# A change to a kernel

A Trainium2 kernel in raw Bass. Each change is traced through the code before it is run; then its result is given, and at the end why.

## The inputs

From the reference program:

~~~python
D_MODEL = 1024
BATCH = 1
SEQ = 512
DEPTH = 1
GRID_W = 64
CTX_LEN = 256
NORM_EPS = 1e-6
N_MOD = 6
NA_HEADS = 16
NA_HEAD_DIM = 64
NA_WIDTH = NA_HEADS * NA_HEAD_DIM
NA_KH = 8
NA_KW = 16
ROPE_BASE = 10000.0
SSD_WIDTH = 2 * D_MODEL
SSD_HEAD_DIM = 64
SSD_HEADS = SSD_WIDTH // SSD_HEAD_DIM
SSD_GROUPS = 4
SSD_STATE = 128
SSD_CONV = 5
SSD_CHUNK = 128
SSD_XBC = SSD_WIDTH + 2 * SSD_GROUPS * SSD_STATE
N_EXPERTS = 16
EXPERT_FF = 2048
EC_CAPACITY_FACTOR = 2
IN_COLS = 3 * NA_WIDTH + SSD_WIDTH + SSD_XBC + 2 * SSD_HEADS + 2 * D_MODEL
DEPTH_2 = 2
HEAD_DIM = 64
N_HEADS = D_MODEL // HEAD_DIM
N_HEADS_A = N_HEADS // 4
N_HEADS_B = N_HEADS // 4
N_HEADS_C = N_HEADS - N_HEADS_A - N_HEADS_B
WIDTH_A = N_HEADS_A * HEAD_DIM
WIDTH_B = N_HEADS_B * HEAD_DIM
WIDTH_C = N_HEADS_C * HEAD_DIM
DIFF_DIM = HEAD_DIM // 2
ROPE_THETA = 500000.0
ROPE_FRACTION = 4
Q_BLOCK = 128
MOBA_BLOCK = 256
MOBA_TOPK = 3
MOBA_Q_CHUNK = 32
SW_BLOCK = 128
CONV_WIDTH = 3
EPS = 1e-6
def setup_inputs(seed=0):
    out = dict(first_inputs(seed))
    for name, value in second_inputs(seed + 1).items():
        if name != "x":
            out[name + "_2"] = value
    return out
def setup_inputs(seed=0):
    import zlib
    import numpy as np
    out = dict(_drawn_inputs(seed))
    spreads = {}
    factors = {'norm_post_ffn': 7.358,
     'na_rpb': 8.0,
     'ssd_d_skip': 3.347,
     'g_mix_2': 3.477,
     'lambda_k1_2': 4.677,
     'lambda_q2_2': 3.232,
     'lambda_k2_2': 3.15,
     'g_diff_2': 5.768,
     'g_ffn_2': 3.087,
     'conv_b_2': 5.911,
     'g_final_2': 2.839}
    for name, (base, spread) in spreads.items():
        noise = np.random.default_rng([zlib.crc32(name.encode()), seed]).standard_normal(out[name].shape)
        drawn = base * np.exp(spread * noise) if base else spread * noise
        out[name] = jnp.asarray(drawn.astype(out[name].dtype))
    for name, factor in factors.items():
        out[name] = (out[name] * factor).astype(out[name].dtype)
    return out
~~~

## The kernel

This version passes the check below. Parts that the changes do not touch are left out, as marked.

~~~python
import itertools
import math
import numpy as np
import concourse.bass as bass
from concourse import mybir
from contextlib import ExitStack
F32 = mybir.dt.float32
I32 = mybir.dt.int32
ALU = mybir.AluOpType
ACT = mybir.ActivationFunctionType
AX = mybir.AxisListType
EPS = 1e-6
NEG = -1e30
MAGIC = 12582912.0
WSLOT = 2048
# ... lines 16 to 18 left out
    parts, at, n = [], {}, 0
# ... lines 20 to 22 left out
        at[name] = (n, n + a.shape[1])
# ... lines 24 to 26 left out
        at[group] = (sum(b - a for g, (a, b) in at.items() if len(g) == 1), n)
# ... lines 28 to 62 left out
class Marks:
    def __init__(self):
        self.at, self.count, self.final = {}, {}, False
    def restart(self):
        self.count, self.final = {}, True
    def up(self, sem, *keys, by=1):
        v = self.count.get(id(sem), 0) + by
        self.count[id(sem)] = v
        for k in keys:
            assert self.at.setdefault(k, (sem, v)) == (sem, v), k
        return sem, by
# ... lines 74 to 87 left out
class Pool:
    def __init__(self, bufs):
        self.bufs, self.place = bufs, {}
# ... lines 91 to 93 left out
    def take(self, key, among=None):
        free = [k for k in among or range(len(self.bufs)) if k not in self.held]
        k = min(free, key=lambda k: self.taken.get(k, k - 100))
        self.n += 1
        before, self.taken[k], self.user[k], self.place[key] = self.user.get(k), self.n, key, k
        return self.bufs[k], before
# ... lines 100 to 102 left out
        for key in keys:
# ... lines 104 to 106 left out
    def of(self, key):
        return self.bufs[self.place.get(key, 0)]
# ... lines 109 to 139 left out
def build(nc, A, out):
    ctx = ExitStack()
    with ctx:
# ... lines 143 to 145 left out
        def S(name):
            if name not in sems:
                sems[name] = ctx.enter_context(nc.semaphore(name))
            return sems[name]
        M = Marks()
        up, at, now, mark = M.up, M.get, M.now, M.mark
        def sb(a, n):
            return arena[:, a:a + n]
# ... lines 154 to 159 left out
        def dram(name, shape):
            return nc.dram_tensor(name, shape, F32, kind="Internal").ap()
# ... lines 162 to 179 left out
        NW = 5
        WR = place(NW * WSLOT)
# ... lines 182 to 187 left out
        BASE = top[0]
# ... lines 189 to 197 left out
        def ring(bufs):
            rings.append(Pool(bufs))
            return rings[-1]
        W = ring([WR[:, i * WSLOT:(i + 1) * WSLOT] for i in range(NW)])
        slots = list(range(NW))
        def sp_block(sp, key, nk, n, src):
            buf, before = W.take(key, slots)
            if before:
                sp.wait_ge(*at("wfree", before))
            sp.dma_start(r3(buf[:, 0:nk * n], n), src).then_inc(*up(S(f"w_in{W.place[key]}"), ("wfull", key), by=16))
        def sp_cols(sp, nm, src, rows, c0, n, r0=0):
            step = WSLOT // n
# ... lines 210 to 213 left out
        def wt(nm, kt, n):
            step = WSLOT // n
            return W.of((nm, kt // step))[:, (kt % step) * n:(kt % step + 1) * n]
# ... lines 217 to 223 left out
        def pe_gemm(pe, nm, nkt, n, outs, stat, mov, pool, done):
            step = WSLOT // n
            for idx, i in enumerate(outs):
                b = open_bank(pe, (nm, i), pool)
                for kt in range(nkt):
                    if idx == 0 and kt % step == 0:
                        pe.wait_ge(*at("wfull", (nm, kt // step)))
# ... lines 231 to 234 left out
                    if idx == len(outs) - 1 and (kt % step == step - 1 or kt == nkt - 1):
                        keys.append(("wfree", (nm, kt // step)))
# ... lines 237 to 306 left out
        def act_tile_sums(act, nm, X, i, junk, halves=(0, 1)):
            for h in halves:
                act.wait_ge(*at("X", nm, i, h))
                act_half_square(act, X[:, i, HALF[h]], junk, col(xsum[h], i), ("xs", nm, i, h))
# ... lines 311 to 316 left out
        def dve_tile_rows(dve, nm, X, i, xn):
            dve_tile_root(dve, nm, i)
            dve.tensor_scalar(xn[:, i, 0:512], X[:, i, 0:512], rx[:, i:i + 1], None, ALU.mult).then_inc(*up(S("dve_xn"), ("xn", nm, i, 0)))
        def act_tile_rows(act, nm, X, i, xn):
            act.wait_ge(*at("rx", nm, i))
            act.activation(xn[:, i, 512:1024], X[:, i, 512:1024], ACT.Copy, bias=0.0, scale=rx[:, i:i + 1]).then_inc(*up(S("act_xn"), ("xn", nm, i, 1)))
        def pe_tile_turn(pe, nm, i, xn, pools):
            for h in range(2):
                key = (nm, "T", i, h)
                b = open_bank(pe, key, pools[h])
                pe.wait_ge(*at("xn", nm, i, h))
                for c in range(4):
                    t = pe.transpose(b[:, c * 128:(c + 1) * 128], xn[:, i, h * 512 + c * 128:h * 512 + (c + 1) * 128], ident)
# ... lines 330 to 352 left out
        xT = A["x"].rearrange("a (t p) d -> p (a t) d", p=128)
        HT = r3(sb(BASE, 6144), 768)
        PB = BASE + 6144
# ... lines 356 to 359 left out
        xn = r3(sb(S0 + 6144, 6144), 1024)
# ... lines 361 to 365 left out
        bc1 = lambda ap: ap.rearrange("a n -> (a n)").partition_broadcast(128)
# ... lines 367 to 376 left out
        gamD = dram("gam_scratch", [2, 1024])
# ... lines 378 to 380 left out
        def pe_ada_product(pe, chunk, half):
            a = ("ada", chunk, half)
            b = open_bank(pe, a, PALL)
            for kt in range(8):
                if kt % 4 == 0:
                    pe.wait_ge(*at("wfull", (a, kt // 4)))
                g = kt % 3
                mm = pe.matmul(b[32 * g:32 * g + 32, :], cv3[:, kt, :], wt(a, kt, 512), start=kt < 3, stop=kt > 4)
                if kt % 4 == 3:
                    mm.then_inc(*up(S("pe_ada"), ("wfree", (a, kt // 4)), ("full", a) if kt == 7 else ("half", a)))
# ... lines 391 to 411 left out
        xn_x, xn_c = xn[:, 0:4, :], xn[:, 4:6, :]
        ssq_of = {"x": (ssq1[:, 0:4], rs1[:, 0:4]), "c": (ssq1[:, 4:6], rs1[:, 4:6])}
        def pe_turned_x(pe, half):
            for j in range(4 * half, 4 * half + 4):
                if j == 0:
                    for i in range(4):
                        pe.wait_ge(*at("xn", "x", i))
                pe_turn(pe, ("HT", "x", j), PALL, [xn_x[:, i, j * 128:(j + 1) * 128] for i in range(4)], "pe_turn")
        def pe_turned_c(pe, half):
            for jp in (2 * half, 2 * half + 1):
                if jp == 0:
                    for i in range(2):
                        pe.wait_ge(*at("xn", "c", i))
# ... lines 425 to 443 left out
        def sp_vec(sp, groups, key):
            for col, r, ap, n in vec_src:
                if col in groups:
                    sp.dma_start(stage[r:r + n, col * 128:(col + 1) * 128], ap).then_inc(*up(S(f"vec_in{groups[0]}"), by=16))
            mark(key, S(f"vec_in{groups[0]}"))
        def sp_start(sp):
            sp_vec(sp, (0,), ("vec", 0))
            sp.dma_start(consts, csrc).then_inc(*up(S("consts_in"), ("consts",), by=16))
# ... lines 452 to 464 left out
        def act_scaled(act, nm, i, src, dst):
            act.activation(dst, src, ACT.Copy, bias=0.0, scale=ssq_of[nm][0][:, i:i + 1]).then_inc(*up(S("act_xn"), ("xn", nm, i)))
        def act_start(act):
            for i in range(4):
                act.dma_start(xin[:, i, :], xT[:, i, :]).then_inc(*up(S(f"x_in{i}"), ("x_in", i), by=16))
            act.dma_start(cin, A["ctx"].rearrange("a (t p) d -> p (a t) d", p=128)).then_inc(*up(S("c_in"), ("c_in",), by=16))
# ... lines 471 to 475 left out
            for i in (0, 1):
                act.wait_ge(*at("x_in", i))
# ... lines 478 to 501 left out
        def dve_scaled(dve, nm, i, src, dst):
            dve.tensor_scalar(dst, src, ssq_of[nm][0][:, i:i + 1], None, ALU.mult).then_inc(*up(S("dve_xn"), ("xn", nm, i)))
# ... lines 504 to 507 left out
        def dve_start(dve):
            dve_vec(dve, 0)
            for i in (2, 3):
                dve.wait_ge(*at("x_in", i))
# ... lines 512 to 561 left out
        yD = dram("yT_scratch", [128, 16, 512])
        acsD = dram("acs_scratch", [64, 512])
        rp = dram("rpb_copies", [16, 59640])
        cursor = [S0]
        def bufs(n, w):
# ... lines 567 to 569 left out
        xs0 = bufs(1, 3072)[0]
        pads1 = ring(bufs(2, 776))
        acc1 = bufs(1, 772)[0]
        xsF = [bufs(1, 768)[0], spare[:, 0:768]]
        bt0 = bufs(1, 768)[0]
        zs0 = bufs(1, 2048)[0]
        FREE = cursor[0]
        BF = r3(bufs(1, 3072)[0], 768)
        CF = r3(bufs(1, 2048)[0], 512)
        BT2 = [r3(x_, 128) for x_ in [bt0] + bufs(1, 768)]
        xs2 = [r3(x_, 512) for x_ in [xs0] + bufs(1, 3072)]
        hf, hb = (r3(x_, 512) for x_ in bufs(2, 2048))
        zs2 = [r3(x_, 512) for x_ in [zs0] + bufs(1, 2048)]
        yTb = bufs(2, 512)
        RB = bufs(3, 512)
        ER = bufs(3, 512)
        ADB = ER + [RB[1]]
        XD = bufs(4, 512)
        TY = bufs(3, 512)
        early = bufs(1, 128)[0]
        dt, acs, eac, wst, cdec = bufs(5, 384)
        rows64 = bufs(1, 160)[0]
# ... lines 592 to 605 left out
        def pe_ada_rest(pe):
            for k in range(9):
# ... lines 608 to 611 left out
                elif k:
# ... lines 613 to 618 left out
        def dve_ada_rest(dve):
            for k in range(9):
# ... lines 621 to 625 left out
                elif k:
# ... lines 627 to 635 left out
        def act_ada_rest(act):
# ... lines 637 to 639 left out
            for chunk, half in ADA_REST[4:]:
# ... lines 641 to 644 left out
                act.dma_start(ADB[2][0:1, :], A["b_ada"][:, c0:c0 + 512]).then_inc(*up(S("grow_in"), by=16))
                act.dma_start(ADB[3][0:1, :], nrm[:, half * 512:half * 512 + 512]).then_inc(*up(S("grow_in"), ("grow", chunk, half), by=16))
                act.wait_ge(*at("gam_row", chunk, half))
                before = ("gam", chunk, half)
                act.dma_start(gamD[gi:gi + 1, half * 512:half * 512 + 512], ADB[2][0:1, :]).then_inc(*up(S("gam_out"), before, by=16))
                yield
        def pe_conv(pe, nm, i, pool):
            for part, a, z in ((1, 0, 512), (2, 512, 768)):
                b = open_bank(pe, (nm, i, part), pool)
                for kt in range(8):
                    if i == 0 and part == 1 and kt % 4 == 0:
                        pe.wait_ge(*at("wfull", (nm, kt // 4)))
# ... lines 657 to 660 left out
                if i == 3 and part == 2:
                    keys += [("wfree", (nm, 0)), ("wfree", (nm, 1))]
# ... lines 663 to 697 left out
        def sp_bc(sp):
            for nm, c0, _ in BC:
                sp_cols(sp, nm, A["w_in"], 1024, c0, 512)
                W.hold((nm, 0), (nm, 1))
                yield from idle(4)
                W.let((nm, 0), (nm, 1))
# ... lines 704 to 719 left out
        def act_ssd_rows(act):
            wait_all(act, START_END)
            for d, ap in ((dtb[:, 0:32], A["ssd_dt_bias_fwd"]), (dtb[:, 32:64], A["ssd_dt_bias_bwd"]),
                          (nA[:, 0:32], A["ssd_a_log_fwd"]), (nA[:, 32:64], A["ssd_a_log_bwd"]), (dsk, A["ssd_d_skip"])):
                act.dma_start(d, bc1(ap)).then_inc(*up(S("rows_in"), by=16))
            mark(("rows",), S("rows_in"))
            for r in range(8):
                act.dma_start(bass.AP(rp.tensor, 7455 * r, [[59640, 16], [465, 16], [1, 465]]),
                              bass.AP(A["na_rpb"].tensor, 0, [[465, 16], [0, 16], [1, 465]])).then_inc(*up(S("rpb_out"), by=16))
            mark(("rpb",), S("rpb_out"))
        def dve_ssd_pads(dve):
            wait_all(dve, START_END)
            for p_ in pads1.bufs:
# ... lines 733 to 739 left out
        def pe_dt(pe):
            b = open_bank(pe, "dt", PALL)
            pe.wait_ge(*at("wfull", ("dt", 0)))
            w = r3(W.of(("dt", 0))[:, 0:512], 64)
# ... lines 744 to 746 left out
            mm.then_inc(*up(S("pe_dt"), ("full", "dt"), ("wfree", ("dt", 0))))
# ... lines 748 to 759 left out
        def act_dt(act):
# ... lines 761 to 778 left out
            act.dma_start(acsD, acT).then_inc(*up(S("acs_out"), ("acD",), by=16))
# ... lines 780 to 915 left out
        def first_xd(e, u):
            if u == 0:
                e.wait_ge(*at("full", "atot"))
            elif u == 1:
# ... lines 920 to 990 left out
        def load_rows(act, g, n):
# ... lines 992 to 1005 left out
            for d in range(2):
                act.dma_start(r3(rows_of(k, d), 128), acsD[32 * d + h0:32 * d + h0 + 4, c * 128:(c + 1) * 128].partition_broadcast(128)).then_inc(
                    *up(S(f"rb_in{k % 4}"), *([("rb", g, n)] if d else []), by=16))
# ... lines 1009 to 1027 left out
        def act_chunks(act, g):
# ... lines 1029 to 1038 left out
            for n in range(10):
# ... lines 1040 to 1043 left out
                elif n == 6:
# ... lines 1045 to 1066 left out
        def act_finish(act, g, part):
            for i in (2 * part, 2 * part + 1):
                key, t = ("fin", g, i), 4 * g + i
                act.wait_ge(*at("full", key))
                if t > 1:
                    act.wait_ge(*at("yD", t - 2))
# ... lines 1073 to 1079 stand in the diff
            act.wait_ge(*now(S("act_uu")))
            act_first_guess(act, ("ssd", g), ssy, small[:, 0:4], 512.0)
        def dve_scale_z(dve, g):
            zs = zs2[g % 2]
            dve_rstd(dve, ("ssd", g), ssy, small[:, 0:4], 512.0)
            for c in range(4):
# ... lines 1086 to 1141 left out
        def dve_second(dve, g, n):
# ... lines 1143 to 1145 left out
            for d in range(2):
# ... lines 1147 to 1152 left out
                elif d == 0:
# ... lines 1154 to 1273 left out
        def act_att_2(act, J):
# ... lines 1275 to 1288 left out
            def outs(i, u):
# ... lines 1290 to 1295 left out
                elif u.last and p % 2:
# ... lines 1297 to 1383 left out
        def pe_rope_proj(pe, nm, i, src, key, pool):
            b = open_bank(pe, (key, "raw"), pool)
            if i == 0:
                pe.wait_ge(*at("wfull", (nm, 0)))
# ... lines 1388 to 1398 left out
        def dve_rope(dve, key, tmp, sin, half, dests, before=()):
# ... lines 1400 to 1412 left out
        SB = PB + 9408
# ... lines 1414 to 1418 left out
        dcon = sb(o, 1024); o += 1024
        dsrc = con_load("d", dcon)
# ... lines 1421 to 1434 left out
        ntab = [[sb(o + 1024 * c + 512 * e, 512) for e in range(2)] for c in range(2)]; o += 2048
        assert o <= 53200, o
        o = SB + 5120
        mix = r3(sb(o + 4096, 2048), 1024)
        moe = r3(sb(o + 6144, 4096), 1024)
# ... lines 1440 to 1446 stand in the diff
        def place_cols(ap, qt):
            return edges(ap) if qt == 0 else by_cols(ap)[:, :, 56 - 16 * qt:72 - 16 * qt]
        def block_cols(ap, qt):
            ap = ap[:, 128 * qt:128 * qt + 128]
            return r3(ap, 16) if qt else ap.rearrange("p (r a b) -> p r a b", a=2, b=8)
        class Near:
# ... lines 1453 to 1494 left out
            def pool_tables(self, pool, i):
                if i % 4 == 3 and i < 31:
                    pool_near_edge(pool, i // 4 + 1)
                elif i % 4 == 0 and i:
                    pool_near_mid(pool, i // 4)
        NEAR = Near()
        def act_near_raw(act, p):
            for c in range(2):
# ... lines 1503 to 1505 left out
                act.dma_start(r3(braw[c], 32), src).then_inc(*up(S("near_in"), by=16))
# ... lines 1507 to 1537 left out
        def pe_na_qk(pe, n, pool):
            for r in range(4):
                nm, i = ("qk"[r // 2], n), r % 2
                mm = pe_rope_proj(pe, nm, i, HT, ("na", n, r), pool)
                mm.then_inc(*up(S("pe_qk"), ("full", (("na", n, r), "raw")), *([("wfree", (nm, 0))] if r == 1 else [])))
                if r > 1:
# ... lines 1544 to 1546 left out
                    mm.then_inc(*up(S("pe_qk"), ("full", ("kc", n, i)), *([("wfree", (nm, 0))] if r == 3 else [])))
# ... lines 1548 to 1571 left out
        def wait_all(e, keys):
            for k in keys:
                e.wait_ge(*at(*k))
# ... lines 1575 to 1604 left out
        def dve_na_qk(dve, n, after=None):
            if n == 0:
                wait_all(dve, SET0)
                dve.wait_ge(*at("dcon"))
            for r in range(4):
                if r:
                    dve_na_rope(dve, n, r - 1)
                elif after is not None:
# ... lines 1613 to 1624 left out
        def pool_na_qk(pool, n):
            if n == 0:
                wait_all(pool, SET0)
                pool.wait_ge(*at("dcon"))
# ... lines 1629 to 1662 left out
        def act_branch_ssd(act):
            for half in range(2):
                for n, _ in enumerate(act_gates(act, "s", half)):
                    if half == 0 and n == 2:
                        wait_all(act, [*ROWS_END, ("full", ("s2", "na", last_unit(NEAR.units, 2), 1)), ("roped", ("na", 3, 3)), ("full", ("o2", "na", 3))])
                        for a, z, part in yT_parts:
                            act.dma_start(part, yD[:, a:z, :]).then_inc(*up(S("yT_in"), by=16))
# ... lines 1670 to 1716 left out
                    pool.wait_ge(*at("gated", "n", half, i))
                    pool.tensor_tensor(uT[:, t, :], uT[:, t, :], tmpE[t % 2], ALU.add).then_inc(*up(S("pool_u"), ("uT", t)))
        X = r3(sb(BASE, 4096), 1024)
        HTm = r3(sb(SB + 11264, 4096), 512)
        HT2 = r3(sb(PB, 4096), 512)
# ... lines 1722 to 1727 stand in the diff
        gam1 = sb(BASE + 4096, 1024)
        def pe_out1(pe):
            for j in range(8):
                pe.wait_ge(*at("uT", j))
            def banks_of(i):
# ... lines 1733 to 1735 left out
            for i in range(4):
# ... lines 1737 to 1740 left out
                if i:
                    pe_tile_turn(pe, "r1", i - 1, h2, banks_of(i - 1))
                if i > 1:
                    pe_logits(pe, i - 2, banks_of(i - 2))
            pe_logits(pe, 2, banks_of(2))
            pe_tile_turn(pe, "r1", 3, h2, banks_of(3))
# ... lines 1747 to 1756 stand in the diff
            act.wait_ge(*at("wr0"))
            act.wait_ge(*at("eps"))
            act.preload_act_table_set(LNEXP)
            for i in range(4):
                for h in range(2):
                    act.wait_ge(*at("full", (("wo1", h), i)))
                    act_branch_half(act, "r1", h, i, PS.of((("wo1", h), i)), junk2)
                if i:
# ... lines 1765 to 1770 stand in the diff
            dve.wait_ge(*at("X_in"))
            for i in range(4):
                dve_branch_root(dve, "r1", i)
                for h in range(2):
                    key = (("wo1", h), i)
                    dve.scalar_tensor_tensor(out=mix[:, i % 2, HALF[h]], in0=PS.of(key), scalar=rm[:, i:i + 1], in1=gam1[:, HALF[h]], op0=ALU.mult,
                                             op1=ALU.mult).then_inc(*up(S("dve_res"), ("free", key), ("mg", "r1", i, h)))
                    dve.wait_ge(*now(S("dve_res")))
                    dve.tensor_tensor(X[:, i, HALF[h]], X[:, i, HALF[h]], mix[:, i % 2, HALF[h]], ALU.add).then_inc(*up(S("dve_res"), ("X", "r1", i, h)))
                if i:
                    dve_tile_cols(dve, "r1", i - 1, 0, HTm, SC2, SH2)
                if i > 1:
                    dve_logits(dve, i - 2)
                dve_tile_rows(dve, "r1", X, i, h2)
            dve_logits(dve, 2)
            dve_tile_cols(dve, "r1", 3, 0, HTm, SC2, SH2)
# ... lines 1787 to 1794 left out
        tabs = [sb(BASE + 4096 + 512 * i, 512) for i in range(4)]
        MS = PB + 4 * WSLOT
        TS = DSLOT + 4 * WSLOT
# ... lines 1798 to 1800 left out
        slot, iota, m8, inv2 = sb(TS, 64), sb(TS + 64, 64), sb(TS + 128, 8), sb(TS + 136, 4)
        lamv, gd, lam4 = sb(TS + 144, 16), sb(TS + 160, 2), sb(TS + 288, 256)
        sel16, wr_ = sb(TS + 544, 16), sb(TS + 560, 256)
        assert MS + 1216 <= SB and TS + 816 <= 53200
        inits = [0.8 - 0.6 * math.exp(-0.3 * l) for l in range(2)]
        ROPES = {"d": (tabs[2], tabs[3], 4), "b": (tabs[0], tabs[1], 8)}
        def act_tables(act):
            act.wait_ge(*at("slot"))
            act.wait_ge(*at("xs", "r1", 3, 1))
            act.dma_start(inv2, A["consts"][:, at_["invb"][0]:at_["invb"][0] + 4]).then_inc(*up(S("pos_in"), by=16))
            act.dma_start(posi, A["positions"].rearrange("a n -> (a n)").partition_broadcast(128)).then_inc(*up(S("pos_in"), ("pos",), by=16))
            for i, nme in enumerate(("lambda_q1", "lambda_k1", "lambda_q2", "lambda_k2")):
                act.dma_start(lam4[:, i * 64:(i + 1) * 64], A[nme].rearrange("a n -> (a n)").partition_broadcast(128)).then_inc(
                    *up(S("lam_in"), ("lam_in", i), by=16))
            for h in range(2):
                for l in range(2):
                    act.dma_start(gd[64 * h:64 * h + 64, l:l + 1], A["g_diff"][l:l + 1, :].rearrange("l (f o) -> (l f) o", o=1)).then_inc(
                        *up(S("gd_in"), by=16))
# ... lines 1819 to 1850 left out
        def dve_lambdas(dve):
# ... lines 1852 to 1857 left out
            dve.tensor_reduce(lamv[:, 0:4], r3(lam4[:, 0:128], 32), AX.X, ALU.add).then_inc(*up(v, ("lamsum",)))
# ... lines 1859 to 1866 left out
        Pb, Pg = r3(sb(SB + 4096, 512), 128), r3(sb(SB + 4608, 512), 128)
        xgb, yob = r3(sb(SB, 1024), 128), sb(SB + 2048, 1024)
        PTm = [sb(SB + 1024 + 512 * i, 512) for i in range(2)]
        hidT = r3(sb(SB + 9216, 2048), 128)
        hidb = [sb(DSLOT - 1024, 1024), sb(SB + 3072, 1024)]
# ... lines 1872 to 1875 left out
        gam2 = h2.rearrange("p a b -> p (a b)")[:, 0:1024]
        logR = sb(MS, 512)
        def pe_logits(pe, i, pools):
# ... lines 1879 to 1882 left out
            for h in range(2):
                pe.wait_ge(*at("HT", "r1", i, h))
# ... lines 1885 to 1902 left out
        def pe_router(pe):
# ... lines 1904 to 1910 left out
            pe_turn(pe, "slot", PALL, [slotT[0:16, i * 128:(i + 1) * 128] for i in range(4)], "pe_router")
# ... lines 1912 to 1919 left out
        def dve_router(dve):
# ... lines 1921 to 1923 left out
            dve.tensor_reduce(sv16[:, 0:4], b, AX.X, ALU.max).then_inc(*up(v))
# ... lines 1925 to 1927 left out
            dve.tensor_reduce(sv16[:, 4:8], r3(aff, 16), AX.X, ALU.add).then_inc(*up(v))
# ... lines 1929 to 1947 left out
            dve.wait_ge(*at("full", "slot"))
            dve.tensor_copy(slot, PS.of("slot")[:, 0:64]).then_inc(*up(v, ("free", "slot"), ("slot",)))
            dve.wait_ge(*now(v))
        def dve_places(dve, m):
# ... lines 1952 to 1954 left out
            for i in range(4):
                dve.tensor_tensor(r3(Pb[:, i, :], 64), bc(slot[:, i * 16 + 2 * m:i * 16 + 2 * m + 2], 64), rep(iota, 2),
# ... lines 1957 to 2026 left out
        def sp_once(sp, n):
            if n == 0:
                slots[:] = range(NW, NW + 8)
            elif n == 8:
                slots[:] = range(NW)
            elif n == 13:
                for h in range(2):
                    sp.wait_ge(*at("full", (("wo1", h), 3)))
                slots[:] = [NW + 8]
            elif n == 14:
# ... lines 2037 to 2046 stand in the diff
                if m == 0:
                    sp_once(sp, next(blocks))
                sp_block(sp, key, 2, 1024, src[r0:r0 + 256, c0:c0 + 1024].rearrange("(k p) n -> p k n", p=128))
            for s in range(2):
                for wn, w in (("g", A["w_exp_gate"]), ("u", A["w_exp_up"])):
# ... lines 2052 to 2057 left out
        def pe_pair(pe, names, nkb, lhs, key):
            banks = [open_bank(pe, (key, n), PALL) for n in range(2)]
            for kb in range(nkb):
                for j in range(2):
                    pe.wait_ge(*at("wfull", (names[j], kb)))
                for k in range(2):
                    kt = 2 * kb + k
                    for n in range(2):
                        for j in range(2):
                            w = W.of((names[j], kb))[:, k * 1024 + n * 512:k * 1024 + n * 512 + 512]
                            mm = pe.matmul(banks[n][64 * j:64 * j + 64, :], lhs[:, kt, 64 * j:64 * j + 64], w, start=kt == 0, stop=kt == 2 * nkb - 1)
                            keys = [("wfree", (names[j], kb))] if k and n else []
# ... lines 2070 to 2078 left out
        def pe_experts(pe, m):
            pe.wait_ge(*at("xgs", m, 0 if m else "a"))
            for s in range(2):
                for wn in ("g", "u"):
                    for kb in pe_pair(pe, [("e", m, s, wn, j) for j in range(2)], 4, xgb, ("hid", m, s, wn)):
# ... lines 2084 to 2086 left out
                        elif s == 0 and wn == "g" and kb == 1:
# ... lines 2088 to 2094 left out
            for kb in pe_pair(pe, [("d", m, j) for j in range(2)], 8, hidT, ("yo", m)):
# ... lines 2096 to 2102 left out
                elif kb == 5:
                    pe_last_sums(pe, range(3), [k for k in PALL if k not in [PS.place[(("yo", 7), n)] for n in range(2)]])
        def act_experts(act, m):
            for s in range(2):
                for n in range(2):
                    act.wait_ge(*at("full", (("hid", m, s, "g"), n)))
                    act.activation(hidb[s][:, n * 512:n * 512 + 512], PS.of((("hid", m, s, "g"), n)), ACT.Silu, bias=0.0, scale=1.0).then_inc(
                        *up(S("act_hid"), ("free", (("hid", m, s, "g"), n)), ("silu", m, s, n)))
            if m == 1:
                for n in range(4):
                    act_sines(act, n)
# ... lines 2114 to 2120 stand in the diff
                act.activation(yob[:, n * 512:n * 512 + 512], PS.of(key), ACT.Copy, bias=0.0, scale=1.0).then_inc(
                    *up(S("act_yo"), ("free", key), ("yo", m, n)))
        def dve_hidden(dve, m, s):
            for n in range(2):
                key = (("hid", m, s, "u"), n)
                d = hidb[s][:, n * 512:n * 512 + 512]
# ... lines 2127 to 2153 left out
        gam2 = sb(SB + 4096, 1024)
        junkm = [hidb[0][:, HALF[h]] for h in range(2)]
        def pe_moe_end(pe):
            for n in range(2):
                pe.wait_ge(*at("yo", 7, n))
            pe.wait_ge(*at("PTm", 7))
            pe_last_scatter(pe, range(3))
# ... lines 2161 to 2167 stand in the diff
                    for n in range(2):
                        act.wait_ge(*at("full", ("sc", 7, i, n)))
                        act_branch_half(act, "r2", n, i, PS.of(("sc", 7, i, n)), junkm)
                if 0 < i < 5:
                    act_tile_sums(act, "r2", X, i - 1, junkm)
                    act_tile_rows(act, "r2", X, i - 1, h2)
                if i > 1:
                    act_tile_cols(act, "r2", i - 2, 1, HT2, attn_scale(0), None)
        def dve_moe_end(dve):
            dve.wait_ge(*at("gam2"))
            for i in range(6):
                if i < 4:
                    dve_branch_root(dve, "r2", i)
                    for h in range(2):
                        key = ("sc", 7, i, h)
# ... lines 2183 to 2188 stand in the diff
                    dve_tile_rows(dve, "r2", X, i - 1, h2)
                if i > 1:
# ... lines 2191 to 2196 stand in the diff
        def attn_scale(L):
            return lambda j: gmix2[:, L * 8 + j:L * 8 + j + 1]
        def mlp_scale(L):
            return lambda j: gffn2[:, L * 8 + j:L * 8 + j + 1]
        o = PB + 4096
# ... lines 2202 to 2209 left out
        gcon = sb(o, at_["g"][1] - at_["g"][0]); o += at_["g"][1] - at_["g"][0]
        gsrc = con_load("g", gcon)
# ... lines 2212 to 2214 left out
        assert o <= DSLOT + 2 * WSLOT, o
# ... lines 2216 to 2241 left out
        def pe_qk_2(pe, L, n, pool):
            for r in range(4):
                nm, i = (("q2", "k2")[r // 2], L, n), r % 2
                mm = pe_rope_proj(pe, nm, i, HT2, rope2(L, n, r), pool)
                mm.then_inc(*up(S("pe_qk"), ("full", (rope2(L, n, r), "raw")), *([("wfree", (nm, 0))] if i else [])))
# ... lines 2247 to 2325 left out
        class Causal:
# ... lines 2327 to 2342 left out
            def table_ready(self, u, c):
                return [("gcon",)] if self.id == 0 and u.pair == 0 and u.qt == 0 else []
# ... lines 2345 to 2374 left out
        def dve_out_2(dve, L):
            for half in range(2):
                for i in range(4):
                    key, d = (("wo", L, 0, half), i), X[:, i, HALF[half]]
# ... lines 2379 to 2381 left out
        def pe_last_out_2(pe, L):
            for j in (6, 7):
                pe.wait_ge(*at("oT2", L, j))
            for i in range(4):
                for half in range(2):
                    nm = ("wo", L, 6, half)
                    b = open_bank(pe, (nm, i), PALL)
                    if i == 0:
                        pe.wait_ge(*at("wfull", (nm, 0)))
                    for kt in range(2):
                        mm = pe.matmul(b, oT2[:, 6 + kt, i * 128:(i + 1) * 128], wt(nm, kt, 512), start=kt == 0, stop=kt == 1)
                    mm.then_inc(*up(S("pe_out2"), ("full", (nm, i)), *([("wfree", (nm, 0))] if i == 3 else [])))
# ... lines 2394 to 2396 left out
        def act_last_out_2(act, L):
            nm = ("f", L)
            for i in range(6):
                if i > 1:
                    act_tile_cols(act, nm, i - 2, 1, HT2, mlp_scale(L), None)
                if i < 4:
                    act_tile_sums(act, nm, X, i, junk3)
                if 0 < i < 5:
                    act_tile_rows(act, nm, X, i - 1, xnb)
        def dve_last_out_2(dve, L):
            nm = ("f", L)
            for i in range(6):
                if i < 4:
                    for half in range(2):
                        key, d = (("wo", L, 6, half), i), X[:, i, HALF[half]]
                        dve.wait_ge(*at("full", key))
                        dve.wait_ge(*at("Xo", L, half, i))
                        dve.tensor_tensor(d, PS.of(key), d, ALU.add).then_inc(*up(S("dve_X"), ("free", key), ("X", nm, i, half)))
                if i > 1:
                    dve_tile_cols(dve, nm, i - 2, 0, HT2, mlp_scale(L), None)
                if 0 < i < 5:
                    dve_tile_rows(dve, nm, X, i - 1, xnb)
# ... lines 2419 to 2423 left out
        def sp_mlp(sp, L):
            Wu = A["w_up_2"][L]
            for s in range(11):
                for kg in range(2):
                    key = (("up", L, s), kg)
                    buf, before = W.take(key, slots)
                    if before:
                        sp.wait_ge(*at("wfree", before))
                    for v in range(2):
                        sp.dma_start(r3(buf, 512)[:, :, 256 * v:256 * v + 256],
                                     Wu[kg * 512:kg * 512 + 512, 2816 * v + 256 * s:2816 * v + 256 * s + 256].rearrange("(k p) n -> p k n", p=128)).then_inc(
                            *up(S(f"w_in{W.place[key]}"), ("wfull", key) if v else ("whalf", key), by=16))
            for half in range(2):
                sp_cols(sp, ("dn", L, half), A["w_down_2"][L], 2816, 512 * half, 512)
        def pe_mlp(pe, L):
# ... lines 2439 to 2443 left out
            for g in range(6):
                nk = 4 if g < 5 else 2
                pe.wait_ge(*at("wfull", (nm, g)))
                pe.wait_ge(*at("act", L, min(4 * g + 3, 21)))
                for i in range(4):
# ... lines 2449 to 2451 left out
                    if i == 3:
                        keys.append(("wfree", (nm, g)))
                    if keys:
                        mm.then_inc(*up(S("pe_down"), *keys))
        def pe_up_first(pe, L):
            nm = ("up", L, 0)
            banks = [open_bank(pe, (nm, i), PALL) for i in range(4)]
            for t in range(2):
                for i in range(4):
                    if t == 0 and 0 < i < 3:
                        pe_tile_turn(pe, ("f", L), i + 1, xnb, (PALL, PALL))
                    for kt in range(8):
                        if i == 0 and kt % 4 == 0:
                            if t == 0:
                                pe.wait_ge(*at("wfull", (nm, kt // 4)))
# ... lines 2467 to 2470 left out
                        keys = [("wfree", (nm, kt // 4))] if t and i == 3 and kt % 4 == 3 else []
# ... lines 2472 to 2475 left out
        def pe_down_tile(pe, L, i):
            nm = ("dn", L, 1)
            b = open_bank(pe, (nm, i), PALL)
            for kt in range(22):
                if i == 0 and kt % 4 == 0:
                    pe.wait_ge(*at("wfull", (nm, kt // 4)))
                mm = pe.matmul(b, actT[:, kt, i * 128:(i + 1) * 128], wt(nm, kt, 512), start=kt == 0, stop=kt == 21)
                keys = [("full", (nm, i))] if kt == 21 else []
                if i == 3 and (kt % 4 == 3 or kt == 21):
                    keys.append(("wfree", (nm, kt // 4)))
# ... lines 2486 to 2491 left out
        def act_mlp(act, L):
            for n, (s, i) in enumerate(UPS):
# ... lines 2494 to 2497 left out
                elif n == 0:
# ... lines 2499 to 2530 left out
        def dve_down(dve, L, half, i, nm):
            key, d = (("dn", L, half), i), X[:, i, HALF[half]]
            dve.wait_ge(*at("full", key))
            dve.tensor_tensor(d, PS.of(key), d, ALU.add).then_inc(*up(S("dve_X"), ("free", key), ("X", nm, i, half)))
# ... lines 2535 to 2543 left out
        def act_between(act):
            nm = ("a", 1)
            act.preload_act_table_set(LNEXP)
            for i in range(4):
                act_tile_sums(act, nm, X, i, junk3, (0,))
            for i in range(4):
                act_tile_sums(act, nm, X, i, junk3, (1,))
                act_tile_rows(act, nm, X, i, xnb)
# ... lines 2552 to 2557 left out
        def dve_between(dve):
# ... lines 2559 to 2561 left out
            for i in range(4):
                dve_down(dve, 0, 1, i, nm)
                dve_tile_rows(dve, nm, X, i, xnb)
# ... lines 2565 to 2571 left out
        gf, ob = sb(DSLOT + 320, 1024), xnb
        def act_end(act):
            act.preload_act_table_set(LNEXP)
            for half in range(2):
                for i in range(4):
                    act_tile_sums(act, "end", X, i, junk3, (half,))
        def dve_end(dve):
            for i in range(4):
                dve_down(dve, 1, 0, i, "end")
            for i in range(4):
                dve_down(dve, 1, 1, i, "end")
                dve_tile_root(dve, "end", i)
                if i == 0:
                    dve.wait_ge(*at("gf"))
                for h in range(2):
                    dve.scalar_tensor_tensor(out=ob[:, i, HALF[h]], in0=X[:, i, HALF[h]], scalar=col(rx, i), in1=gf[:, HALF[h]], op0=ALU.mult,
                                             op1=ALU.mult).then_inc(*up(S("dve_ob"), ("ob", i, h)))
        def sp_end(sp):
            for i in range(4):
                for h in range(2):
                    sp.wait_ge(*at("ob", i, h))
                    sp.dma_start(out[0, i * 128:(i + 1) * 128, HALF[h]], ob[:, i, HALF[h]]).then_inc(*up(S("out_done"), ("out", i, h), by=16))
            sp.wait_ge(*at("out", 3, 1))
        PLAN0 = (([1, 1, 1, 0, 0] + [1, 0] * 5) * 3 + [1, 1, 1, 0, 0] + [1, 1, 1, 0, 1, 0, 1, 0, 1, 0])
        def sp_program(sp):
            slots[:] = range(NW)
# ... lines 2598 to 2601 left out
                run(sp_proj(sp, g + 1))
            for part in (sp_na_qk(sp, 0), sp_na_qk(sp, 1), sp_na_v(sp, 0), sp_na_v(sp, 1), sp_na_qk(sp, 2), sp_na_qk(sp, 3)):
                run(part)
            sp_branch_ssd(sp)
            sp_branch_na(sp)
            sp_out1(sp)
            wait_all(sp, [("full", (("bs", 1), 3)), ("full", (("bn", 1), 3)), ("oT2", "na", 6), ("oT2", "na", 7)])
            for m in range(8):
                sp_experts(sp, m)
            slots[:] = [*range(NW), NW + 2, NW + 3]
            for L in range(2):
                sp_first_2(sp, L)
                for n in range(3):
                    run(sp_proj_2(sp, L, n + 1))
                run(sp_out_2(sp, L, 0, 6))
                run(sp_out_2(sp, L, 6, 2))
                sp_mlp(sp, L)
            sp_end(sp)
# ... lines 2620 to 2649 left out
        def act_program(act):
# ... lines 2651 to 2658 left out
            act.dma_start(ncon, nsrc).then_inc(*up(S("near_in"), by=16))
# ... lines 2660 to 2671 left out
            for L in range(2):
                if L == 0:
                    act_first_of_0(act)
                else:
                    act_between(act)
                pace(act_att_2(act, CAUSAL[L]), chain(*[act_proj_2(act, L, n) for n in (1, 2, 3)]), PLAN2)
# ... lines 2678 to 2684 stand in the diff
            last_conv[0] = None
            dve_start(dve)
            dve_ssd_pads(dve)
            weave(dve_bc(dve), dve_ada_rest(dve), 1)
            proj = dve_proj(dve, 0)
            weave(take(proj, 5), dve_dt(dve), 0.5, 1.0)
# ... lines 2691 to 2752 left out
_NAMES = {'positions_2': 'positions', 'lambda_q1_2': 'lambda_q1', 'lambda_k1_2': 'lambda_k1',
          'lambda_q2_2': 'lambda_q2', 'lambda_k2_2': 'lambda_k2', 'g_diff_2': 'g_diff', 'g_final_2': 'g_final'}
def kernel(**inputs):
# ... lines 2756 to 2758 left out
    arrays, A = {}, {}
    consts, at = shape_constants()
    for name in _INS + ["consts"]:
# ... lines 2762 to 2765 left out
        A[_NAMES.get(name, name)] = nc.dram_tensor(f"in_{name}_dram", a.shape, mybir.dt.from_np(a.dtype), kind="ExternalInput").ap()
# ... lines 2767 to 2771 left out
~~~

## The check

Each version is built for the chip and then run in the instruction-level simulator with its race detector on. The run must end, and the outputs must be finite and agree with the reference within bounds. A version can fail by a data race, a semaphore race, a deadlock, NaN or inf, wrong values, a read of memory that it has not written, or a refusal by the build. The simulator fills memory that was never written with NaN and refuses most reads of bytes that still belong to an earlier tile.

## Change 1, to the kernel above

~~~diff
--- before.py
+++ after.py
@@ -1073,7 +1073,7 @@
                 act.activation(yTb[t % 2], PS.of(key), ACT.Copy, bias=0.0, scale=gssd[:, t:t + 1]).then_inc(*up(S("act_fin"), ("free", key)))
                 act.wait_ge(*now(S("act_fin")))
                 if t == 11:
-                    act.dma_start(dcon, dsrc).then_inc(*up(S("dcon_in"), ("dcon",), by=16))
+                    act.dma_start(dcon, dsrc).then_inc(*up(S("con_in"), ("dcon",), by=16))
                 act.dma_start(yD[:, t, :], yTb[t % 2]).then_inc(*up(S(f"y_out{t % 2}"), ("yD", t), by=16))
         def act_z_guess(act, g):
             act.preload_act_table_set(LNEXP)
@@ -1440,7 +1440,8 @@
         DSLOT = o + 11264
         assert DSLOT + 4 * WSLOT <= 53200
         W.bufs += [sb(DSLOT + WSLOT * i, WSLOT) for i in range(4)] + [sb(PB + WSLOT * i, WSLOT) for i in range(4)]
-        W.bufs += [sb(SB + 2048, WSLOT), sb(BASE + 4096, WSLOT), sb(SB + 11264, WSLOT), sb(SB + 11264 + WSLOT, WSLOT)]
+        W.bufs += [sb(SB + 2048, WSLOT), sb(BASE + 4096, WSLOT), sb(SB + 11264, WSLOT), sb(SB + 11264 + WSLOT, WSLOT),
+                   sb(BASE, WSLOT), sb(BASE + WSLOT, WSLOT), sb(SB + 9216, WSLOT)]
         nacos, nasin, near, edge = con("nacos"), con("nasin"), con("near"), con("edge")
         by_cols = lambda ap: r3(ap, 64)
         edges = lambda ap: ap.rearrange("p (r a b) -> p r a b", a=8, b=8)[:, :, 0:8:7, :]
@@ -1722,6 +1723,7 @@
         def sp_out1(sp):
             for half in range(2):
                 sp_cols(sp, ("wo1", half), A["w_out"], 1024, 512 * half, 512)
+        xD = dram("X_scratch", [128, 4, 1024])
         SC2, SH2 = (lambda j: mc[:, 3, j, 0:1]), (lambda j: mc[:, 2, j, 0:1])
         h2 = r3(sb(SB + 5120, 4096), 1024)
         junk2 = [sb(BASE + 5120 + 512 * h, 512) for h in range(2)]
@@ -1747,10 +1749,10 @@
             pe_logits(pe, 3, banks_of(3))
         def act_out1(act):
             act.wait_ge(*at("branch_end"))
-            act.dma_start(X, xT).then_inc(*up(S("X_in"), ("X_in",), by=16))
+            act.dma_start(X, xT).then_inc(*up(S("X_io"), ("X_in",), by=16))
             for k in range(4):
                 act.wait_ge(*at("gam", 2 if k < 2 else 5, k % 2))
-            act.dma_start(gam1, gamD[0:1, :].rearrange("a n -> (a n)").partition_broadcast(128)).then_inc(*up(S("gam1_in"), ("gam1",), by=16))
+            act.dma_start(gam1, gamD[0:1, :].rearrange("a n -> (a n)").partition_broadcast(128)).then_inc(*up(S("gain_in"), ("gam1",), by=16))
             act.dma_start(iota, fsrc).then_inc(*up(S("iota_in"), ("iota",), by=16))
             act.wait_ge(*at("wr0"))
             act.dma_start(r3(wr_, 32)[:, :, 0:16], A["w_router"].rearrange("(k p) e -> p k e", p=128)).then_inc(*up(S("wr_in"), ("wr",), by=16))
@@ -1765,6 +1767,7 @@
                     act_tile_cols(act, "r1", i - 1, 1, HTm, SC2, SH2)
                 act_tile_sums(act, "r1", X, i, junk2)
                 act_tile_rows(act, "r1", X, i, h2)
+                act.dma_start(xD[:, i, :], X[:, i, :]).then_inc(*up(S("X_io"), *([("X_out",)] if i == 3 else []), by=16))
             act_tile_cols(act, "r1", 3, 1, HTm, SC2, SH2)
         def dve_out1(dve):
             dve.wait_ge(*at("gam1"))
@@ -2037,10 +2040,22 @@
                 wait_all(sp, [("mg", "r1", 3, 1), ("yx", "r1", 3)])
                 slots[:] = [NW + 9]
             elif n == 15:
+                sp.wait_ge(*at("X_out"))
+                wait_all(sp, [("xn", "r1", 3, 0), ("xn", "r1", 3, 1)])
+                slots[:] = [NW + 12, NW + 13]
+            elif n == 17:
                 sp.wait_ge(*at("full", ("h2", 3, 1)))
                 slots[:] = [NW + 10, NW + 11]
-            elif n == 17:
+            elif n == 19:
+                sp.wait_ge(*at("full", "slot"))
+                slots[:] = [NW + 14]
+            elif n == 20:
                 slots[:] = range(NW + 8)
+        def act_X_back(act):
+            for key in ((("e", 0, 0, "u", 1), 3), (("e", 0, 1, "g", 0), 0), (("d", 7, 0), 7)):
+                act.wait_ge(*at("wfull" if key[0][1] else "wfree", key))
+            for i in range(4):
+                act.dma_start(X[:, i, :], xD[:, i, :]).then_inc(*up(S(f"x_in{i}"), ("X_back", i), by=16))
         def sp_experts(sp, m):
             blocks = itertools.count()
             def block(key, src, r0, c0):
@@ -2114,7 +2129,9 @@
             if m < 7:
                 act_gather(act, m + 1)
             if m == 6:
-                act.dma_start(gam2, gamD[1:2, :].rearrange("a n -> (a n)").partition_broadcast(128)).then_inc(*up(S("gam2_in"), ("gam2",), by=16))
+                act.dma_start(gam2, gamD[1:2, :].rearrange("a n -> (a n)").partition_broadcast(128)).then_inc(*up(S("gain_in"), ("gam2",), by=16))
+            if m == 7:
+                act_X_back(act)
             for n in range(1 if m == 7 else 2):
                 key = (("yo", m), n)
                 act.wait_ge(*at("full", key))
@@ -2161,7 +2178,7 @@
             pe_last_sums(pe, (3,), PALL)
             pe_last_scatter(pe, (3,))
         def act_moe_end(act):
-            act.dma_start(gcon, gsrc).then_inc(*up(S("gcon_in"), ("gcon",), by=16))
+            act.dma_start(gcon, gsrc).then_inc(*up(S("con_in"), ("gcon",), by=16))
             act.preload_act_table_set(LNEXP)
             for i in range(6):
                 if i < 4:
@@ -2183,6 +2200,8 @@
                         dve.scalar_tensor_tensor(out=moe[:, i, HALF[h]], in0=PS.of(key), scalar=rm[:, i:i + 1], in1=gam2[:, HALF[h]], op0=ALU.mult,
                                                  op1=ALU.mult).then_inc(*up(S("dve_res"), ("free", key), ("mg", "r2", i, h)))
                         if i == 3:
+                            if h == 0:
+                                dve.wait_ge(*at("X_back", i))
                             dve.wait_ge(*now(S("dve_res")))
                             dve.tensor_tensor(X[:, i, HALF[h]], X[:, i, HALF[h]], moe[:, i, HALF[h]], ALU.add).then_inc(*up(S("dve_res"), ("X", "r2", i, h)))
                 if 0 < i < 5:
@@ -2191,6 +2210,7 @@
                     dve_tile_cols(dve, "r2", i - 2, 0, HT2, attn_scale(0), None)
         def pool_moe_end(pool):
             for i in range(3):
+                pool.wait_ge(*at("X_back", i))
                 for h in range(2):
                     pool.wait_ge(*at("mg", "r2", i, h))
                     pool.tensor_tensor(X[:, i, HALF[h]], X[:, i, HALF[h]], moe[:, i, HALF[h]], ALU.add).then_inc(*up(S("pool_res"), ("X", "r2", i, h)))
@@ -2678,7 +2698,7 @@
                 act_last_out_2(act, L)
                 if L:
                     act.wait_ge(*at("attn_end", L))
-                    act.dma_start(gf, A["g_final"].partition_broadcast(128)).then_inc(*up(S("gf_in"), ("gf",), by=16))
+                    act.dma_start(gf, A["g_final"].partition_broadcast(128)).then_inc(*up(S("gain_in"), ("gf",), by=16))
                 act_mlp(act, L)
             act_end(act)
         def dve_program(dve):
~~~

### Trace

1. The hunks in order.
   - act_finish: the `dcon` load counts on `con_in` instead of `dcon_in`.
   - W.bufs: three slots are added, NW+12 = BASE..+2048, NW+13 = BASE+2048..+4096, NW+14 = SB+9216..+11264.
   - New DRAM `xD` [128,4,1024].
   - act_out1: X load on `X_io`, gam1 on `gain_in`; after each row tile a store X[:, i] -> xD on `X_io`, with key X_out at i == 3.
   - sp_once: n == 15 opens slots 12 and 13, n == 17 opens 10 and 11, n == 19 opens 14, n == 20 opens range(NW+8). New act_X_back.
   - act_experts: gam2 on `gain_in`, act_X_back at m == 7.
   - act_moe_end: gcon on `con_in`. dve_moe_end and pool_moe_end: waits on X_back. act_program: gf on `gain_in`.

2. Slot indices. The old list is NW ring slots, 4 at DSLOT (NW..NW+3), 4 at PB (NW+4..NW+7), then NW+8 = SB+2048, NW+9 = BASE+4096, NW+10 and NW+11 = SB+11264 onward. The additions are NW+12, 13, 14 = 17, 18, 19. X = BASE..BASE+4096 as [128,4,1024], so 12 covers X tiles 0 and 1, and 13 covers tiles 2 and 3. NW+14 = SB+9216..11264 is exactly `hidT` (SB+9216, 2048) and also the tail of h2 (SB+5120..9216)? h2 ends at SB+9216, so there is no overlap. mix = o+4096 with o = SB+5120 gives SB+9216..11264, the same bytes as slot 14. moe = SB+11264..15360.

3. Shared semaphores: `con_in`. dcon is issued at t == 11 and gives 16; gcon in act_moe_end gives 32. Does any wait for 16 race with the increment to 32? DVE and Pool wait for dcon in n == 0 of na_qk; gcon is issued after m == 7, whose inputs pass through DVE and Pool work that follows those waits. Both waits are long ordered. Counts above 16 come only after the first DMA is consumed. Closed.

4. `gain_in`: gam1 = 16, gam2 = 32, gf = 48. dve_out1 waits for 16 first. ACT issues gam2 at m == 6, after waiting on matmuls of expert 6, which need DVE's places and hidden products, later in DVE's order than dve_out1. gf comes after attn_end of L = 1, which follows dve_moe_end's gam2 wait. Closed.

5. `X_io`: X_in is value 16, and four stores reach 32, 48, 64, 80; X_out is 80 = all five DMAs in full. Two or more stores in flight share the semaphore, but the only wait is for the total, so no partial fill can satisfy it. X_in is waited for at 16 by DVE; the first store is issued after act_tile_sums of "r1" tile 0, which waits on ("X","r1",0,h), which DVE raises after its X_in wait. So the increment to 32 is ordered after the wait.

6. Does each store read final X? act_tile_sums waits on ("X","r1",i,0) and ("X","r1",i,1). Both writers are DVE tensor_tensor increments. The store reads X[:, i, :] on ACT's queue after those waits. Nothing writes X tile i again before the return. Closed.

7. sp at n == 15: blocks of m == 0. `wait_ge X_out` means all stores have read X. Other readers of X: DVE's dve_tile_rows reads X[:, i, 0:512], ending at ("xn","r1",i,0); ACT's act_tile_rows reads the upper half, ending at ("xn","r1",i,1); ACT squares read X, before act_tile_rows on ACT. DVE and ACT engine completion is FIFO and the waits for i = 3 cover i = 0..2. act_tile_sums squares are before act_tile_rows on the same engine. Is the key's semaphore ambiguous between engines? `dve_xn` and `act_xn` are each raised by one engine. Closed.

8. The counters of blocks. Each pair of experts has gate and up for two s: names (e,0,s,wn,j), kb 0..3, giving 2·2·2·4 = 32 blocks for e and 16 for d. Are orders j-inner? Lines 2052 to 2057 are left out, but pe_pair consumes kb, then j. Order by kb then j: n = 0..7 is (s0,g), n = 8..15 is (s0,u), n = 16..23 is (s1,g). So n = 15 is ("e",0,0,"u",1) kb 3, and n = 16 is ("e",0,1,"g",0) kb 0. These are exactly the first two keys in act_X_back. Slots 12 and 13 are taken by n = 15 and 16; n = 17, 18 take 10 and 11; n = 19 takes 14; n = 20 onward uses range(NW+8).

9. act_X_back's wait: `at("wfull" if key[0][1] else "wfree", key)`. Question: for which keys is key[0][1] truthy? For key ((“e”,0,0,"u",1),3), key[0] = ("e",0,0,"u",1) and key[0][1] = 0, so "wfree". Same for the second. For (("d",7,0),7), key[0][1] = 7, so "wfull". So ACT waits until both blocks laid over X were consumed by PE, then until a late d block has loaded, a pacing wait. Closed for the overwrite of slots 12 and 13.

10. Could slots 12 and 13 be taken again after that? n = 20 restores range(NW+8), m ≥ 1 does not call sp_once, later lists hold NW and NW+2, +3. No. Does the pacing wait deadlock? ("d",7,0) kb 7 is block 14 or 15 of d at m = 7, loaded by SP over slots 0..12; its slot's predecessor is 13 takes earlier, d kb 0..1 or an e block of s1, u. act_X_back stands in act_experts(7) before the `yo` evacuation but after the hidden part for both s. PE frees d kb 0, 1 without ACT's yo work: the banks for yo(7) are opened before, needing frees of earlier banks. d kb 1 consumption needs hidT from silu and DVE of m = 7, already done on ACT before this point. Predecessor frees therefore do not depend on ACT's later steps, except the sc banks, which DVE frees. Closed.

11. w_in{slot} of the slot for ("d",7,0) kb 7: the next take of that slot by sp_proj_2 needs its wfree and increments w_in again. ACT's wait for wfull could be met by a later increment, if SP reuses the slot before ACT waits. Reuse requires PE to finish d kb 7 and SP to start L = 0's loads. At that time ACT may not yet have passed its wait if ACT were slow. ACT's wait stands before evacuation of yo 7, and nothing forces ACT to pass before PE frees the slot: PE consumes d kb 7 needing nothing that ACT does after that wait. SP then waits wfree and issues the next DMA on that semaphore, while ACT's wait ≥ v may be unordered with the increment v+16. The value is monotonic, so the wait's meaning stays true; but the checker counts "a wait that different increments can meet".

12. Test that question. Which slot? After the last expert, `slots[:] = [*range(NW), NW+2, NW+3]`, and the least recently taken is chosen. At m = 7 the ring has 13 slots 0..12; the last 13 takes are spread cyclically. The d order is kb with j inner or similar: (d,7,0) kb 7 is take 47 of 48, second last. The seven slots of the new list are ranked by last take, so this slot is reused only if in the list, and within 7 takes.

13. What lies between? sp_first_2 and sp_proj_2 takes of q2/k2 blocks run ahead of PE. The reuse waits `wfree` of (d,7,0) kb 7, raised by PE in the last step of the d loop. That PE step follows `kb == 5: pe_last_sums`, whose lines are left out; its banks for (“yo”,7) are held. pe_pair's last matmuls do not wait on ACT. ACT, before the wait, has m == 7's hidden part only, all needed by hidT; then the wait. An in-order ACT queue would normally reach it while PE is still in the eight kb steps, but no edge says so.

14. Does the passing code have comparable waits? ACT's plain data waits are on `full` keys whose later increments on the same semaphore are also unordered. PE's engine semaphores therefore rise past a waiter freely, from one in-order engine. For DMA semaphores a later increment of a full 16 comes only after the earlier load completed, as SP waited on wfree, which PE raised after its own wfull wait. So the value v is reached by its own DMA in every order, and the two loads cannot mix partial counts. The wait can only be met by its own increments; the wait is sound by meaning.

15. Slot 14, n = 19: the bytes SB+9216..11264 are `mix` and `hidT`. SP waits for ("full","slot"), PE's slot transposes in pe_router. mix's last reader in dve_out1 is DVE's X add for tile 3, raised at ("X","r1",3,1). Slot's transpose follows DVE's router work, which follows dve_out1 in order. Closed for mix. For hidT: first written at m = 0 by turns after silu×u of s = 0. Slot 14 holds block n = 19 = (e,0,1,"g",1) kb 1, consumed by PE in s = 1, "g". In pe_experts later lines turn hidden s = 0 into hidT during s = 1 (most of lines 2084 to 2094 left out). PE reads the slot at kb 1 of (s1, g); the turn of s = 0's hidden would be evacuated after PE's transposes. If those transposes come after kb 1 in the PE queue, the evacuation's `full` wait orders it after the read; the position is in the left out lines.

16. Slots 10, 11 at n = 17: HTm's bytes SB+11264..15360; readers are logits and pe_router's transposes ("full",("h2",3,1)) as before, with n later by two. They overlay moe. Same wait as before. Closed.

17. X_back side. ACT issues X loads on `x_in{i}`, previously 16, now 32. dve waits X_back 3 in dve_moe_end before the h = 0 add, and Pool waits for 0..2. Later X readers wait on ("X","r2",i,h). Old x_in waits at 16 came at the start. Other bytes in BASE..+4096 between (gatherers, tables at BASE+4096 up) do not touch X; xgs reads h2. Do any readers want X between? act_branch_half reads PSUM only. Closed. xD DRAM: stores finished by X_out, waited for by SP; ACT's read follows through wfree of n = 15, whose load SP issued after that wait. Ordered.

18. Forecast: the riskiest new access is slot 14 over hidT, whose closing order lies in unprinted lines, followed by the `w_in` wait on ACT. A pass is expected.

Verdict before the run: it passes the check (chance of passing: 70 in 100).

### Result

The version passed the check. It also gave the right result on a Trainium2 chip.

## Why change 1 passed

A near version deadlocked:

~~~text
DeadlockException: Deadlock detected!
simulate(): machine quiescent with 25 timeline(s) still parked — deadlock:
  Core 0: DVE waits for SP, SP waits for PE, PE waits for DVE.
  Core 0: DVE is stuck at I-11050 (CustomDveAnt, kernel.py:500): x_in2 (Sem126) is 16 and must be >= 32. SP I-1006 (DMACopy, kernel.py:2063) would add 16, but comes 472 instructions after I-81, where SP is stuck.
  Core 0: SP is stuck at I-81 (DMACopy, kernel.py:207): pe_ada (Sem130) is 4 and must be >= 7. PE I-1307 (Matmult, kernel.py:399) would add 1, but comes 3 instructions after I-1304, where PE i
~~~

From that version to this one (the hunks that bear on the fault; one other is left out):

~~~diff
--- before.py
+++ after.py
@@ -1767,4 +1768,5 @@
                 act_tile_sums(act, "r1", X, i, junk2)
                 act_tile_rows(act, "r1", X, i, h2)
+                act.dma_start(xD[:, i, :], X[:, i, :]).then_inc(*up(S("X_io"), *([("X_out",)] if i == 3 else []), by=16))
             act_tile_cols(act, "r1", 3, 1, HTm, SC2, SH2)
         def dve_out1(dve):
@@ -2036,5 +2038,4 @@
                 slots[:] = [NW + 8]
             elif n == 14:
-                sp_X_out(sp)
                 wait_all(sp, [("mg", "r1", 3, 1), ("yx", "r1", 3)])
                 slots[:] = [NW + 9]
@@ -2051,15 +2052,9 @@
             elif n == 20:
                 slots[:] = range(NW + 8)
-        xD = dram("X_scratch", [128, 4, 1024])
-        def sp_X_out(sp):
-            for i in range(4):
-                for h in range(2):
-                    sp.wait_ge(*at("X", "r1", i, h))
-                sp.dma_start(xD[:, i, :], X[:, i, :]).then_inc(*up(S("X_io"), *([("X_out",)] if i == 3 else []), by=16))
-        def sp_X_back(sp):
-            for key in (("e", 0, 0, "u", 1), 3), (("e", 0, 1, "g", 0), 0):
-                sp.wait_ge(*at("wfree", key))
-            for i in range(4):
-                sp.dma_start(X[:, i, :], xD[:, i, :]).then_inc(*up(S(f"x_in{i}"), ("X_back", i), by=16))
+        def act_X_back(act):
+            for key in ((("e", 0, 0, "u", 1), 3), (("e", 0, 1, "g", 0), 0), (("d", 7, 0), 7)):
+                act.wait_ge(*at("wfull" if key[0][1] else "wfree", key))
+            for i in range(4):
+                act.dma_start(X[:, i, :], xD[:, i, :]).then_inc(*up(S(f"x_in{i}"), ("X_back", i), by=16))
         def sp_experts(sp, m):
             blocks = itertools.count()
@@ -2136,4 +2131,6 @@
             if m == 6:
                 act.dma_start(gam2, gamD[1:2, :].rearrange("a n -> (a n)").partition_broadcast(128)).then_inc(*up(S("gain_in"), ("gam2",), by=16))
+            if m == 7:
+                act_X_back(act)
             for n in range(1 if m == 7 else 2):
                 key = (("yo", m), n)
@@ -2632,5 +2629,4 @@
             for m in range(8):
                 sp_experts(sp, m)
-            sp_X_back(sp)
             slots[:] = [*range(NW), NW + 2, NW + 3]
             for L in range(2):
~~~

`up` adds to one count per semaphore in the order in which the kernel's Python emits instructions, and stores that count as the key's wait value. A semaphore raised from two engine programs gets values in emission order, not run order. The riskiest place is therefore `x_in{i}`, used in `act_start` and again for `X_back`.

In the near version `sp_X_back` issued the reloads from SP. The message shows DVE early on, with `x_in2` at 16 and a need for 32, and the missing 16 belonging to SP I-1006, 472 instructions beyond I-81. So the reload had been counted first, and ("x_in", 2) became 32. SP's reload must then have been emitted before ACT's first load; the lines that set the order of the programs are left out. DVE waited for SP, SP for PE's `pe_ada`, and PE for DVE.

Here `act_X_back` issues them on ACT, after `act_start` in the same program, so x_in is 16 and X_back is 32 in both orders. The stores moved too: X_in, four stores and X_out all stand on ACT, giving 16 and 80 on `X_io`. `con_in` and `gain_in` are likewise raised by ACT alone.

The bytes are kept by `sp.wait_ge(*at("X_out"))` with the two `xn` waits before slots NW+12 and NW+13, and by the two `wfree` waits before the reload. The counting rule comes from the printed `up`; the message agrees with it.

The trace in hindsight. The forecast was right. Steps 5 and 17 gave the right values, 16 and 80, 16 and 32, and steps 7 to 9 closed the overlay; none asked which engine's program counts first, the near version's fault.

Step 5, "the only wait is for the total", holds for the stores alone: `X_io` is waited for at 16 and at 80, as the step's next sentence says. Step 6, "Nothing writes X tile i again before the return": blocks n = 15 and 16 load weights over X. Step 10, "later lists hold NW": the later list is 0 to 4, 7 and 8. Step 14, "comes only after the earlier load completed", fails for DMA semaphores at large: `sp_mlp` issues two loads per block on one semaphore.

Step 15 rested on left-out lines. The pass settles its slot 14 doubt and the `w_in` doubt of steps 11 to 13 for the checker.

To carry over. When a change shares one semaphore between early and late transfers under a counter kept in emission order, check that all its increments stand in one engine's program, in run order.
